# A change to a kernel

A Trainium2 kernel in Tile. Each change is traced through the code before it is run; then its result is given, and at the end why.

## The inputs

From the reference program:

~~~python
D_MODEL = 2048
BATCH = 1
SEQ = 256
DEPTH = 1
N_HEADS = 16
HEAD_DIM = 128
ATT_WIDTH = N_HEADS * HEAD_DIM
MOBA_BLOCK = 256
MOBA_TOPK = 3
QUERY_CHUNK = 32
LRU_WIDTH = D_MODEL
LRU_BLOCKS = 16
LRU_BLOCK_W = LRU_WIDTH // LRU_BLOCKS
CONV_WIDTH = 4
LRU_C = 8.0
D_FF = int(math.ceil(8 * D_MODEL / 3 / 256)) * 256
IN_COLS = 3 * ATT_WIDTH + 2 * LRU_WIDTH + 2 * D_MODEL
SPLIT_POINTS = (ATT_WIDTH, 2 * ATT_WIDTH, 3 * ATT_WIDTH,
                3 * ATT_WIDTH + LRU_WIDTH, 3 * ATT_WIDTH + 2 * LRU_WIDTH,
                3 * ATT_WIDTH + 2 * LRU_WIDTH + D_MODEL)
EPS = 1e-6
NEG_INF = -1e30
kernel_name = "moba_rglru_gated_hybrid"
_drawn_inputs = setup_inputs
def setup_inputs(seed: int = 0) -> dict:
    key = jax.random.key(seed)
    ks = jax.random.split(key, 20)
    L = DEPTH
    nrm = lambda k, shape, fan_in: jax.random.normal(k, shape, jnp.float32) * fan_in ** -0.5
    u = jax.random.uniform(ks[11], (L, LRU_WIDTH), jnp.float32, minval=0.9, maxval=0.999)
    a0 = u ** (1.0 / LRU_C)
    lam = jnp.log(a0) - jnp.log1p(-a0)
    return {
        "x": jax.random.normal(ks[0], (BATCH, SEQ, D_MODEL), jnp.float32),
        "norm1_w": 1.0 + 0.05 * jax.random.normal(ks[1], (L, D_MODEL), jnp.float32),
        "w_in": nrm(ks[2], (L, D_MODEL, IN_COLS), D_MODEL),
        "q_norm_w": 1.0 + 0.05 * jax.random.normal(ks[3], (L, HEAD_DIM), jnp.float32),
        "k_norm_w": 1.0 + 0.05 * jax.random.normal(ks[4], (L, HEAD_DIM), jnp.float32),
        "conv_w": nrm(ks[5], (L, CONV_WIDTH, LRU_WIDTH), CONV_WIDTH),
        "conv_b": 0.01 * jax.random.normal(ks[6], (L, LRU_WIDTH), jnp.float32),
        "w_rg_a": nrm(ks[7], (L, LRU_BLOCKS, LRU_BLOCK_W, LRU_BLOCK_W), LRU_BLOCK_W),
        "b_rg_a": 0.01 * jax.random.normal(ks[8], (L, LRU_WIDTH), jnp.float32),
        "w_rg_x": nrm(ks[9], (L, LRU_BLOCKS, LRU_BLOCK_W, LRU_BLOCK_W), LRU_BLOCK_W),
        "b_rg_x": 0.01 * jax.random.normal(ks[10], (L, LRU_WIDTH), jnp.float32),
        "lru_lambda": lam,
        "w_proj_attn": nrm(ks[12], (L, ATT_WIDTH, D_MODEL), ATT_WIDTH),
        "w_proj_lru": nrm(ks[13], (L, LRU_WIDTH, D_MODEL), LRU_WIDTH),
        "w_out": nrm(ks[14], (L, D_MODEL, D_MODEL), D_MODEL),
        "norm2_w": 1.0 + 0.05 * jax.random.normal(ks[15], (L, D_MODEL), jnp.float32),
        "w_ffn_gate": nrm(ks[16], (L, D_MODEL, D_FF), D_MODEL),
        "w_ffn_up": nrm(ks[17], (L, D_MODEL, D_FF), D_MODEL),
        "w_ffn_down": nrm(ks[18], (L, D_FF, D_MODEL), D_FF),
    }
def setup_inputs(seed=0):
    import zlib
    import numpy as np
    out = dict(_drawn_inputs(seed))
    spreads = {}
    factors = {'q_norm_w': 7.271, 'k_norm_w': 7.168, 'conv_b': 3.803, 'b_rg_a': 64.0, 'b_rg_x': 64.0}
    for name, (base, spread) in spreads.items():
        noise = np.random.default_rng([zlib.crc32(name.encode()), seed]).standard_normal(out[name].shape)
        drawn = base * np.exp(spread * noise) if base else spread * noise
        out[name] = __import__('jax').numpy.asarray(drawn.astype(out[name].dtype))
    for name, factor in factors.items():
        out[name] = (out[name] * factor).astype(out[name].dtype)
    return out
~~~

## The kernel

This version passes the check below.

~~~python
import math
from contextlib import ExitStack
import numpy as np
import concourse.bass as bass
import concourse.tile as tile
from concourse import mybir
from concourse._compat import with_exitstack
F32 = mybir.dt.float32
F32R = mybir.dt.float32r
AF = mybir.ActivationFunctionType
OP = mybir.AluOpType
AX = mybir.AxisListType
P = 128
D = 2048
T = 256
H = 16
HD = 128
DFF = 5632
EPS = 1e-6
CB = 512
KT = 4
NB = D // CB
NF = DFF // CB
SCALE = HD ** -0.5
MASKED = 1e30
V_N1, V_N2, V_CW, V_CB, V_BA, V_BX, V_LAM = 0, 16, 32, 96, 112, 128, 144
V_QN, V_KN = 160, 161
NV = 162
@with_exitstack
def layer(ctx: ExitStack, tc: tile.TileContext, x, xT, vecs, w_in, w_rg_a, w_rg_x,
          w_pa, w_pl, w_out, w_g, w_u, w_d, out):
    nc = tc.nc
    pe, act, dve, pool, sync = nc.tensor, nc.scalar, nc.vector, nc.gpsimd, nc.sync
    const = ctx.enter_context(tc.tile_pool(name="const", bufs=1))
    wp = ctx.enter_context(tc.tile_pool(name="wp", bufs=1))
    arena = ctx.enter_context(tc.tile_pool(name="arena", bufs=1))
    tmp = ctx.enter_context(tc.tile_pool(name="tmp", bufs=1))
    small = ctx.enter_context(tc.tile_pool(name="small", bufs=2))
    dram = ctx.enter_context(tc.tile_pool(name="dram", bufs=1, space=bass.MemoryType.DRAM))
    psum = ctx.enter_context(tc.tile_pool(name="psum", bufs=2, space=bass.MemoryType.PSUM))
    ctx.enter_context(tc.manual_schedule())
    x_rows = x.rearrange("(h p) n -> p h n", p=P)
    xT_rows = xT.rearrange("(k p) t -> p k t", p=P)
    out_rows = out.rearrange("(h p) n -> p h n", p=P)
    pieces = []
    def block_pieces(w, col, nk):
        for k in range(0, nk, KT):
            pieces.append((w, k, col))
    plan = []
    def block(kind, j, w, col, nk):
        plan.append((kind, j, len(pieces), nk // KT))
        block_pieces(w, col, nk)
    for b in range(NB):
        for n, kind in enumerate("qkv"):
            block(kind, b, w_in, n * D + b * CB, D // P)
    for j in range(NB):
        block("ga", j, w_in, 5 * D + j * CB, D // P)
    for j in range(NB):
        block("pa", j, w_pa, j * CB, D // P)
    for b in range(NB):
        block("xr", b, w_in, 3 * D + b * CB, D // P)
        block("yr", b, w_in, 4 * D + b * CB, D // P)
        block("gl", b, w_in, 6 * D + b * CB, D // P)
    for j in range(NB):
        block("pl", j, w_pl, j * CB, D // P)
    for j in range(NB):
        block("wo", j, w_out, j * CB, D // P)
    for j in range(NF):
        block("fg", j, w_g, j * CB, D // P)
        block("fu", j, w_u, j * CB, D // P)
    for j in range(NB):
        block("fd", j, w_d, j * CB, DFF // P)
    raw, parts = {}, {}
    def load(n):
        if n >= len(pieces):
            return
        w, k, c = pieces[n]
        raw[n] = wp.tile([P, KT, CB], F32, name="w_raw", bufs=4)
        src = w[k * P:(k + KT) * P, c:c + CB].rearrange("(k p) n -> p k n", p=P)
        if n == 0:
            return src
        if n > 1:
            sync.dma_start(raw[n], src)
        else:
            for s in range(0, KT, 2):
                sync.dma_start(raw[n][:, s:s + 2], src[:, s:s + 2])
    def halves_of(r, hi, lo):
        act.activation(hi, r, AF.Copy)
        dve.tensor_tensor(lo, r, hi.bitcast(F32), op=OP.subtract)
    def split(n, step=2):
        if n >= len(pieces):
            return
        parts[n] = []
        for s in range(2):
            r = raw[n][:, 2 * s:2 * s + 2, :]
            hi = wp.tile([P, 2, CB], F32R, name="w_hi", bufs=4)
            lo = wp.tile([P, 2, CB], F32R, name="w_lo", bufs=4)
            parts[n].append((hi, lo))
            if step == 2:
                halves_of(r, hi, lo)
        if step == 2:
            del raw[n]
    first = const.tile([P, 1], F32, name="first")
    dve.memset(first, 1.0)
    act.activation(first, first, AF.Copy, scale=first)
    vec = const.tile([P, NV], F32, name="vec")
    sync.dma_start(vec, vecs)
    def v(base, k=0):
        return vec[:, base + k:base + k + 1]
    def act_block(tag, name):
        return arena.tile([P, 2, KT, T], F32R, name=name, tag=tag)
    hT = [act_block(f"h{c}", "hT") for c in range(NB)]
    xc = [tmp.tile([P, KT, T], F32, name="xc", tag=f"t{c}") for c in range(NB)]
    def load_x(c):
        sync.dma_start(xc[c], xT_rows[:, c * KT:(c + 1) * KT, :])
    def scaled_part(dst, src, base, c, k):
        s = v(base, c * KT + k)
        act.activation(dst[:, 0, k, :], src[:, k, :], AF.Copy, scale=s)
        dve.scalar_tensor_tensor(dst[:, 1, k, :], src[:, k, :], s, dst[:, 0, k, :].bitcast(F32),
                                 op0=OP.mult, op1=OP.subtract)
    def scaled_parts(dst, src, base, c):
        for k in range(KT):
            scaled_part(dst, src, base, c, k)
    src0 = load(0)
    for k in range(KT):
        sync.dma_start(xc[0][:, k], xT_rows[:, k, :])
        sync.dma_start(raw[0][:, k], src0[:, k])
    load_x(1)
    load(1)
    load_x(2)
    load(2)
    load_x(3)
    split(0, 1)
    for k in range(KT):
        scaled_part(hT[0], xc[0], V_N1, 0, k)
        hi, lo = parts[0][k // 2]
        halves_of(raw[0][:, k], hi[:, k % 2], lo[:, k % 2])
    del raw[0]
    ones = const.tile([P, P], F32, name="ones")
    ident = const.tile([P, P], F32, name="ident")
    dist = const.tile([P, 3 * P], F32, name="dist")
    mhalf = const.tile([P, 16], F32, name="mhalf")
    pool.memset(ones, 1.0)
    pool.memset(mhalf, -0.5)
    pool.affine_select(ident, ones, pattern=[[-1, P]], base=0, channel_multiplier=1,
                       compare_op=OP.is_equal, fill=0.0)
    pool.iota(dist[:, :P], pattern=[[-1, P]], base=0, channel_multiplier=1,
              allow_small_or_imprecise_dtypes=True)
    pool.iota(dist[:, P:], pattern=[[-1, 2 * P]], base=P, channel_multiplier=1,
              allow_small_or_imprecise_dtypes=True)
    pool.affine_select(dist[:, :P], dist[:, :P], pattern=[[-1, P]], base=0, channel_multiplier=1,
                       compare_op=OP.is_ge, fill=MASKED)
    pool.affine_select(dist[:, P:], dist[:, P:], pattern=[[-1, 2 * P]], base=P, channel_multiplier=1,
                       compare_op=OP.is_ge, fill=MASKED)
    def rsqrt_mean(name, ss, n, width, where=small):
        r = where.tile([P, width], F32, name=name)
        pool.tensor_scalar(r, ss, 1.0 / n, EPS, op0=OP.mult, op1=OP.add)
        pool.tensor_tensor(r, r, mhalf[:, :width], op=OP.pow)
        return r
    st = {}
    def rows_of(r):
        box = const.tile([P, T], F32, name="rb")
        def on_pe():
            t = aux()
            for h in range(2):
                pe.transpose(t[:, h * P:(h + 1) * P], r[:, h:h + 1].to_broadcast([P, P]), ident)
            later(1, lambda: act.activation(box, t[:, :T], AF.Copy))
        later(1, on_pe, True)
        return box
    def square(c, src, tags, name):
        if c == 0:
            st["sq"] = feat_tile(tags[0], "sq", tags[2])
            act.activation(st["sq"], src, AF.Square)
        else:
            q = feat_tile(tags[1], "sqj", tags[2])
            act.activation(q, src, AF.Square)
            dve.tensor_tensor(st["sq"], st["sq"], q, op=OP.add)
        if c == NB - 1:
            norm(name)
    def norm(name):
        sq = st["sq"]
        dve.tensor_tensor(sq[:, 0:2], sq[:, 0:2], sq[:, 2:4], op=OP.add)
        dve.tensor_tensor(sq[:, 0], sq[:, 0], sq[:, 1], op=OP.add)
        def sums():
            t = aux()
            for h in range(2):
                pe.matmul(t[:, h:h + 1], sq[:, 0, h * P:(h + 1) * P], ones[:, 0:1], start=True, stop=True,
                          skip_group_check=True)
            def after():
                ss = const.tile([P, 2], F32, name="ss" + name)
                act.activation(ss, t[:, 0:2], AF.Copy)
                st["rstd" + name] = rsqrt_mean("rstd" + name, ss, D, 2, const)
                st["rb" + name] = rows_of(st["rstd" + name])
            later(1, after)
        later(1, sums, True)
    cpos = const.tile([P, 16], F32, name="cpos")
    cneg = const.tile([P, 16], F32, name="cneg")
    def softplus_consts():
        lam = vec[:, V_LAM:V_LAM + 16]
        a, e, z, z2, q = (const.tile([P, 16], F32, name=f"sp{i}") for i in range(5))
        dve.tensor_scalar(a, lam, -1.0, None, op0=OP.mult)
        dve.tensor_tensor(e, a, lam, op=OP.max)
        act.activation(e, e, AF.Exp, scale=-1.0)
        dve.tensor_scalar(z, e, 2.0, None, op0=OP.add)
        dve.reciprocal(z, z)
        dve.tensor_tensor(z, z, e, op=OP.mult)
        dve.tensor_tensor(z2, z, z, op=OP.mult)
        dve.tensor_scalar(q, z2, 1.0 / 19, None, op0=OP.mult)
        for n in (17, 15, 13, 11, 9, 7, 5, 3):
            dve.scalar_tensor_tensor(q, q, 1.0 / n, z2, op0=OP.add, op1=OP.mult)
        dve.scalar_tensor_tensor(q, q, 1.0, z, op0=OP.add, op1=OP.mult)
        dve.tensor_scalar(a, a, 0.0, None, op0=OP.max)
        dve.scalar_tensor_tensor(a, q, 2.0, a, op0=OP.mult, op1=OP.add)
        dve.tensor_scalar(cpos, a, 8.0, None, op0=OP.mult)
        dve.tensor_scalar(cneg, a, -8.0, None, op0=OP.mult)
    tasks = []
    now = [0]
    order = [0]
    def later(delay, fn, on_pe=False):
        order[0] += 1
        tasks.append((now[0] + delay, order[0], on_pe, fn))
    def run_due():
        due = sorted(t for t in tasks if t[0] <= now[0] and not t[2])
        for t in due:
            tasks.remove(t)
            t[3]()
        due = sorted(t for t in tasks if t[0] <= now[0] and t[2])
        if due:
            tasks.remove(due[0])
            due[0][3]()
    def aux():
        return psum.tile([P, 2 * CB], F32, name="aux", tag="aux", bufs=1)
    def transposed(src):
        t = aux()
        tv = t.rearrange("p (k h t) -> p k h t", k=KT, h=2)
        for k in range(KT):
            for h in range(2):
                pe.transpose(tv[:, k, h, :], src[:, h, k * P:(k + 1) * P], ident)
        return t
    def parts_of(dst, src):
        act.activation(dst[:, 0], src, AF.Copy)
        later(1, lambda: dve.tensor_tensor(dst[:, 1], src, dst[:, 0].bitcast(F32), op=OP.subtract))
    def gather(acc, dst, then):
        def half(g):
            d = dst[:, 2 * g:2 * g + 2]
            act.activation(d, acc[g][:, :, 1, :], AF.Copy)
            dve.tensor_tensor(d, acc[g][:, :, 0, :], d, op=OP.add)
        later(0, lambda: half(0))
        later(1, lambda: (half(1), then()))
    def half_tile(tag, name, pool_=None, **kw):
        return (pool_ or tmp).tile([P, 2, CB], F32, name=name, tag=tag, **kw)
    def rows(r):
        return r[:, None, :].to_broadcast([P, KT, T])
    def feat(t):
        return t.rearrange("p (k t) -> p k t", k=KT)
    def feat_tile(tag, name, pool_=None):
        return (pool_ or tmp).tile([P, KT, T], F32, name=name, tag=tag)
    attT, lruT, merged, h2T, mid = [], [], [], [], []
    heads = {}
    def qk_done(kind, b, acc):
        def evac():
            s = half_tile("t0" if kind == "q" else "t1", kind + "s")
            for h in range(2):
                act.activation(s[:, h], acc[:, h], AF.Copy, scale=st["rstd1"][:, h:h + 1])
            sq = half_tile("m8", "sq", arena)
            dve.tensor_tensor(sq, s, s, op=OP.mult)
            ss = small.tile([P, 8], F32, name="ss")
            dve.tensor_reduce(ss, sq.rearrange("p h (n d) -> p (h n) d", d=HD), axis=AX.X, op=OP.add)
            r = rsqrt_mean("rq", ss, HD, 8)
            def scale():
                sv = s.rearrange("p h (n d) -> p (h n) d", d=HD)
                dve.tensor_tensor(sv, sv, r[:, :, None].to_broadcast([P, 8, HD]), op=OP.mult)
                def on_pe():
                    t = transposed(s)
                    def after():
                        d = arena.tile([P, KT, T], F32, name=kind + "T", tag="m4" if kind == "q" else "m5")
                        act.activation(d.rearrange("p k t -> p (k t)"), t, AF.Copy,
                                       scale=v(V_QN if kind == "q" else V_KN))
                        heads[kind, b] = d
                        if kind == "k":
                            scores(b)
                    later(1, after)
                later(1, on_pe, True)
            later(1, scale)
        later(3 if kind == "q" and b == 0 else 1, evac)
    def v_done(b, acc):
        def evac():
            s = half_tile(f"m{9 + b % 2}", "vs", arena)
            for h in range(2):
                act.activation(s[:, h], acc[:, h], AF.Copy, scale=st["rstd1"][:, h:h + 1])
            heads["v", b] = s
        later(1, evac)
    def scores(b):
        box = {}
        def on_pe(pair):
            qT, kT = heads["q", b], heads["k", b]
            t = aux().rearrange("p (a n) -> p a n", a=2)
            for a in range(2):
                hd = 2 * pair + a
                pe.matmul(t[:, a, :P], qT[:, hd, :P], kT[:, hd, :P], start=True, stop=True)
                pe.matmul(t[:, a, P:3 * P], qT[:, hd, P:], kT[:, hd, :], start=True, stop=True,
                          skip_group_check=True)
            def after():
                if pair == 0:
                    box["z"] = arena.tile([P, KT, 3 * P], F32, name="z", tag="m6")
                z = box["z"]
                for a in range(2):
                    hd = 2 * pair + a
                    slope = 2.0 ** (-8.0 * (KT * b + hd + 1) / H)
                    dve.scalar_tensor_tensor(z[:, hd], dist, -slope / SCALE, t[:, a, :3 * P],
                                             op0=OP.mult, op1=OP.add)
                if pair == 1:
                    mx = small.tile([P, 2, KT], F32, name="mx")
                    dve.tensor_reduce(mx[:, 0], z[:, :, :P], axis=AX.X, op=OP.max)
                    dve.tensor_reduce(mx[:, 1], z[:, :, P:], axis=AX.X, op=OP.max)
                    dve.tensor_scalar(mx, mx, -SCALE, None, op0=OP.mult)
                    later(1, lambda: exps(z, mx))
            later(1, after)
        def exps(z, mx):
            sums = small.tile([P, 2, KT], F32, name="sums")
            for hd in range(KT):
                for h, sl in ((0, slice(0, P)), (1, slice(P, 3 * P))):
                    act.activation(z[:, hd, sl], z[:, hd, sl], AF.Exp, bias=mx[:, h, hd:hd + 1],
                                   scale=SCALE, accum_out=sums[:, h, hd:hd + 1])
            later(1, lambda: normal(z, sums))
        def normal(z, sums):
            dve.reciprocal(sums, sums)
            for hd in range(KT):
                for h, sl in ((0, slice(0, P)), (1, slice(P, 3 * P))):
                    dve.tensor_scalar(z[:, hd, sl], z[:, hd, sl], sums[:, h, hd:hd + 1], None, op0=OP.mult)
            later(1, lambda: turn(z, 0), True)
            later(1, lambda: turn(z, 1), True)
        def turn(z, pair):
            t = aux().rearrange("p (a n) -> p a n", a=2)
            for a in range(2):
                hd = 2 * pair + a
                pe.transpose(t[:, a, :P], z[:, hd, :P], ident)
                pe.transpose(t[:, a, P:2 * P], z[:, hd, P:2 * P], ident)
                pe.transpose(t[:, a, 2 * P:3 * P], z[:, hd, 2 * P:], ident)
            def after():
                if pair == 0:
                    box["pT"] = arena.tile([P, KT, 3 * P], F32, name="pT", tag="m7")
                act.activation(box["pT"][:, 2 * pair:2 * pair + 2], t[:, :, :3 * P], AF.Copy)
                if pair == 1:
                    later(0, values, True)
            later(1, after)
        def values():
            pT, vs = box["pT"], heads["v", b]
            t = aux()
            tv = t.rearrange("p (k t) -> p k t", k=KT)
            for hd in range(KT):
                c = slice(hd * HD, (hd + 1) * HD)
                pe.matmul(tv[:, hd, :], vs[:, 0, c], pT[:, hd, :T], start=True, stop=False,
                          skip_group_check=True)
                pe.matmul(tv[:, hd, P:], vs[:, 1, c], pT[:, hd, T:], start=False, stop=True,
                          skip_group_check=True)
            def after():
                d = act_block(f"m{b}", "attT")
                parts_of(d, tv)
                attT.append(d)
            later(1, after)
        later(1, lambda: on_pe(0), True)
        later(1, lambda: on_pe(1), True)
    sg = {}
    def gate_of(s, delay=1):
        dve.tensor_tensor(s, s, rows(st["rb1"]), op=OP.mult)
        later(delay, lambda: act.activation(s, s, AF.Sigmoid))
    def gate_of(s, acc):
        for h in range(2):
            act.activation(s[:, h], acc[:, h], AF.Sigmoid, scale=st["rstd1"][:, h:h + 1])
    def ga_done(j, acc):
        if j % 2 == 0:
            sg["pair"] = arena.tile([P, 2, 2, CB], F32, name="s", tag=f"m{8 + j // 2}")
        sg[j] = sg["pair"][:, j % 2]
        later(0, lambda: gate_of(sg[j], acc))
    def pa_done(j, acc):
        later(0, lambda: dve.tensor_tensor(sg[j], acc, sg[j], op=OP.mult))
    def gl_done(j, acc):
        if j < 2:
            s = (lru["u"], lru["h"])[j][:, 1].rearrange("p k t -> p (k t)")
            s = s.rearrange("p (h n) -> p h n", h=2)
        else:
            s = half_tile(f"t{2 * j - 3}", "sl")
        sg["l", j] = s
        later(0, lambda: gate_of(s, acc))
    def pl_done(j, acc):
        t = half_tile(f"t{j % 2 * 2}", "pl")
        def evac():
            dve.tensor_tensor(t, acc, sg["l", j], op=OP.mult)
            dve.tensor_tensor(t, t, sg[j], op=OP.add)
            later(1, turn, True)
        def turn():
            merged.append(act_block(f"m{j}", "merged"))
            a = transposed(t).rearrange("p (k t) -> p k t", k=KT)
            later(1, lambda: halves_of(a, merged[j][:, 0], merged[j][:, 1]))
        later(0, evac)
    lru = {}
    def xr_done(b, acc):
        wg = tmp.tile([P, 2, KT, P], F32, name="wg", tag="t0")
        for i, w in enumerate((w_rg_a, w_rg_x)):
            sync.dma_start(wg[:, i], w[KT * b:KT * b + KT].rearrange("n c d -> c n d"))
        if b == 0:
            lru["u"] = arena.tile([P, 2, KT, T], F32, name="u", tag="m0")
            lru["h"] = arena.tile([P, 2, KT, T], F32, name="hs", tag="m10")
        u, hs = lru["u"][:, 0], lru["h"][:, 0]
        xp = arena.tile([P, KT, T + 4], F32, name="xp", tag="m3")
        dve.memset(xp[:, :, 0:3], 0.0)
        xv = xp[:, :, 3:T + 3]
        def scaled():
            dve.tensor_tensor(xv, xv, rows(st["rb1"]), op=OP.mult)
            conv(0)
            later(1, lambda: conv(1))
        def conv(g):
            for n in (2 * g, 2 * g + 1):
                f = KT * b + n
                dve.tensor_scalar(u[:, n], xp[:, n, 0:T], v(V_CW, f), v(V_CB, f), op0=OP.mult, op1=OP.add)
                for k in range(1, 4):
                    dve.scalar_tensor_tensor(u[:, n], xp[:, n, k:k + T], v(V_CW + 16 * k, f), u[:, n],
                                             op0=OP.mult, op1=OP.add)
            if g == 1:
                later(1, lambda: gate(0), True)
                later(1, lambda: gate(1), True)
        def gate(i):
            t = aux()
            for n in range(KT):
                pe.matmul(t[:, n * T:(n + 1) * T], wg[:, i, n, :], u[:, n, :], start=True, stop=True,
                          skip_group_check=True)
            def after():
                if i == 0:
                    lru["g"] = arena.tile([P, 2, KT, T], F32, name="ri", tag="m1")
                g = lru["g"]
                for n in range(KT):
                    act.activation(g[:, i, n], t[:, n * T:(n + 1) * T], AF.Sigmoid,
                                   bias=v((V_BA, V_BX)[i], KT * b + n))
                if i == 1:
                    later(1, lambda: decay(g))
            later(1, after)
        def decay(g):
            at = arena.tile([P, 2, KT, T], F32, name="at", tag="m2")
            for n in range(KT):
                f = KT * b + n
                act.activation(at[:, 0, n], g[:, 0, n], AF.Exp, scale=cneg[:, f:f + 1])
                act.activation(at[:, 1, n], g[:, 0, n], AF.Tanh, scale=cpos[:, f:f + 1])
            later(1, lambda: factor(g, at))
        def factor(g, at):
            dve.tensor_tensor(g[:, 0], at[:, 0], at[:, 0], op=OP.mult)
            dve.scalar_tensor_tensor(at[:, 1], g[:, 0], 1.0, at[:, 1], op0=OP.add, op1=OP.mult)
            dve.tensor_tensor(u, u, g[:, 1], op=OP.mult)
            later(1, lambda: act.activation(at[:, 1], at[:, 1], AF.Sqrt))
            later(2, lambda: scan(at))
        def scan(at):
            dve.tensor_tensor(u, u, at[:, 1], op=OP.mult)
            for n in range(KT):
                dve.tensor_tensor_scan(hs[:, n], at[:, 0, n], u[:, n], 0.0, OP.mult, OP.add)
        gather(acc, xv, scaled)
    def yr_done(b, acc):
        s = feat_tile("t2", "yr")
        def then():
            dve.tensor_tensor(s, s, rows(st["rb1"]), op=OP.mult)
            later(2, lambda: act.activation(s, s, AF.Gelu_apprx_tanh))
            later(5, product)
        def product():
            dve.tensor_tensor(s, s, lru["h"][:, 0], op=OP.mult)
            lruT.append(act_block(f"m{4 + b}", "lruT"))
            later(1, lambda: halves_of(s, lruT[b][:, 0], lruT[b][:, 1]))
        gather(acc, s, then)
    x1d = dram.tile([P, NB, 2, CB], F32, name="x1d")
    ss2 = const.tile([P, 2, NB], F32, name="ss2")
    res = {}
    def residual(j, src):
        res[j] = half_tile(f"t{j % 2}", "xb")
        sync.dma_start(res[j], src)
    def wo_done(j, acc):
        xb = res[j]
        def evac():
            dve.tensor_tensor(xb, acc, xb, op=OP.add)
            pool.dma_start(x1d[:, j], xb)
            later(1, turn, True)
        def turn():
            a = transposed(xb).rearrange("p (k t) -> p k t", k=KT)
            def after():
                h2T.append(act_block(f"h{j}", "h2T"))
                scaled_parts(h2T[j], a, V_N2, j)
                later(1, squares)
            later(1, after)
        def squares():
            q = half_tile("t2", "sqj")
            for h in range(2):
                act.activation(q[:, h], xb[:, h], AF.Square, accum_out=ss2[:, h, j:j + 1])
            if j == NB - 1:
                s = const.tile([P, 2], F32, name="ss2s")
                dve.tensor_reduce(s, ss2, axis=AX.X, op=OP.add)
                st["rstd2"] = rsqrt_mean("rstd2", s, D, 2, const)
        later(0, evac)
    ff = {}
    def fg_done(j, acc):
        g = half_tile(f"t{j % 2}", "fg")
        def evac():
            s = half_tile("t2", "fs")
            for h in range(2):
                r = st["rstd2"][:, h:h + 1]
                act.activation(s[:, h], acc[:, h], AF.Sigmoid, scale=r)
                dve.scalar_tensor_tensor(g[:, h], acc[:, h], r, s[:, h], op0=OP.mult, op1=OP.mult)
            ff[j] = g
        later(0, evac)
    def fu_done(j, acc):
        u = half_tile("t3", "fu")
        def evac():
            for h in range(2):
                dve.scalar_tensor_tensor(u[:, h], acc[:, h], st["rstd2"][:, h:h + 1], ff[j][:, h],
                                         op0=OP.mult, op1=OP.mult)
            later(1, turn, True)
        def turn():
            mid.append(act_block(f"m{j}", "mid"))
            a = transposed(u).rearrange("p (k t) -> p k t", k=KT)
            later(1, lambda: halves_of(a, mid[j][:, 0], mid[j][:, 1]))
        later(0, evac)
    def fd_done(j, acc):
        xb = res[j]
        def evac():
            dve.tensor_tensor(xb, acc, xb, op=OP.add)
            sync.dma_start(out_rows[:, :, j * CB:(j + 1) * CB], xb)
        later(0, evac)
    def last_evac(acc, h):
        xb = res[NB - 1]
        for g in range(2):
            c = slice(g * CB // 2, (g + 1) * CB // 2)
            dve.tensor_tensor(xb[:, h, c], acc[:, h, c], xb[:, h, c], op=OP.add)
            (sync, act)[g].dma_start(out_rows[:, h, (NB - 1) * CB + c.start:(NB - 1) * CB + c.stop], xb[:, h, c])
    left = {"pa": attT, "pl": lruT, "wo": merged, "fg": h2T, "fu": h2T, "fd": mid}
    done = {"q": lambda b, a: qk_done("q", b, a), "k": lambda b, a: qk_done("k", b, a), "v": v_done,
            "ga": ga_done, "pa": pa_done, "xr": xr_done, "yr": yr_done, "gl": gl_done, "pl": pl_done,
            "wo": wo_done, "fg": fg_done, "fu": fu_done, "fd": fd_done}
    def tokens_first(acc, a, n, first, last, hs=range(2)):
        for k in range(KT):
            hi, lo = (p[:, k % 2, :] for p in parts[n][k // 2])
            for h in hs:
                ah, al = (a[:, s, k, h * P:(h + 1) * P] for s in range(2))
                o = acc[:, h, :]
                pe.matmul(o, ah, hi, start=(first and k == 0), stop=False)
                pe.matmul(o, ah, lo, start=False, stop=False)
                pe.matmul(o, al, hi, start=False, stop=(last and k == KT - 1))
    def features_first(acc, a, n, first, last):
        for g in range(2):
            for k in range(KT):
                for f in (2 * g, 2 * g + 1):
                    hi, lo = (p[:, k % 2, f * P:(f + 1) * P] for p in parts[n][k // 2])
                    o = acc[g][:, f % 2]
                    start, stop = first and k == 0, last and k == KT - 1
                    pe.matmul(o, hi, a[:, :, k, :], start=start, stop=False, skip_group_check=True)
                    pe.matmul(o[:, 0, :], lo, a[:, 0, k, :], start=False, stop=stop, skip_group_check=True)
    for kind, j, n0, count in plan:
        rows_first = kind not in ("xr", "yr")
        if rows_first:
            acc = psum.tile([P, 2, CB], F32, name="acc", tag="acc", bufs=3)
        else:
            acc = [psum.tile([P, 2, 2, T], F32, name="acc", tag="acc", bufs=3) for g in range(2)]
        src = left.get(kind, hT)
        for i in range(count):
            n = n0 + i
            load(n + 3)
            if 0 < n + 1 < NB:
                scaled_parts(hT[n + 1], xc[n + 1], V_N1, n + 1)
            split(n + 1)
            first, last = i == 0, i == count - 1
            if i == count - 2 and kind == "wo":
                residual(j, x_rows[:, :, j * CB:(j + 1) * CB])
            if i == count - 2 and kind == "fd":
                residual(j, x1d[:, j])
            if n == len(pieces) - 1:
                for h in range(2):
                    tokens_first(acc, src[i], n, first, last, [h])
                    last_evac(acc, h)
                break
            if rows_first:
                tokens_first(acc, src[i], n, first, last)
            else:
                features_first(acc, src[i], n, first, last)
            del parts[n]
            if n < NB:
                square(n, xc[n], ("m8", "m9", arena), "1")
            if n == 48:
                softplus_consts()
            if last:
                done[kind](j, acc)
            run_due()
            now[0] += 1
    while tasks:
        run_due()
        now[0] += 1
_INS = ["x", "xT", "vecs", "w_in", "w_rg_a", "w_rg_x", "w_proj_attn", "w_proj_lru", "w_out",
        "w_ffn_gate", "w_ffn_up", "w_ffn_down"]
def kernel(**inputs):
    import concourse.bacc as bacc
    from concourse.bass_utils import run_bass_kernel_spmd
    a = {k: np.asarray(v) for k, v in inputs.items()}
    def cols(v):
        return v.reshape(-1, P).T
    given = {
        "x": a["x"][0],
        "xT": a["x"][0].T,
        "vecs": np.concatenate(
            [cols(a["norm1_w"][0]), cols(a["norm2_w"][0])]
            + [cols(a["conv_w"][0, k]) for k in range(4)]
            + [cols(a[k][0]) for k in ("conv_b", "b_rg_a", "b_rg_x", "lru_lambda", "q_norm_w", "k_norm_w")],
            axis=1),
    }
    for k in _INS[3:]:
        given[k] = a[k][0]
    nc = bacc.Bacc("TRN2", target_bir_lowering=False, num_devices=1)
    arrays, args = {}, []
    for name in _INS:
        arr = np.ascontiguousarray(given[name])
        arrays[f"in_{name}"] = arr
        args.append(nc.dram_tensor(f"in_{name}", arr.shape, mybir.dt.from_np(arr.dtype), kind="ExternalInput").ap())
    args.append(nc.dram_tensor("out_0", (T, D), F32, kind="ExternalOutput").ap())
    with tile.TileContext(nc) as tc:
        layer(tc, *args)
    r = run_bass_kernel_spmd(nc, [arrays], core_ids=[0])
    return np.ascontiguousarray(r.results[0]["out_0"]).reshape(1, T, D)
~~~

## The check

Each version is built for the chip and then run in the instruction-level simulator with its race detector on. The run must end, and the outputs must be finite and agree with the reference within bounds. A version can fail by a data race, a semaphore race, a deadlock, NaN or inf, wrong values, a read of memory that it has not written, or a refusal by the build. The simulator fills memory that was never written with NaN and refuses most reads of bytes that still belong to an earlier tile. Tile gives a tile its slot at its first write; tiles of one tag take their slots in the order in which the code first writes them, while other ready work may be reordered; a deadlock over slots is found when the kernel is built.

## Change 1, to the kernel above

~~~diff
--- before.py
+++ after.py
@@ -23,6 +23,7 @@
 NF = DFF // CB
 SCALE = HD ** -0.5
 MASKED = 1e30
+SEVEN = (0, 2, 4, 6, 8)
 V_N1, V_N2, V_CW, V_CB, V_BA, V_BX, V_LAM = 0, 16, 32, 96, 112, 128, 144
 V_QN, V_KN = 160, 161
 NV = 162
@@ -68,8 +69,12 @@
     for j in range(NF):
         block("fg", j, w_g, j * CB, D // P)
         block("fu", j, w_u, j * CB, D // P)
-    for j in range(NB):
-        block("fd", j, w_d, j * CB, DFF // P)
+    steps = [[1, 0, 3, 2, 5, 4, 7, 6, 9, 8, 10], list(range(NF))]
+    down0 = len(pieces)
+    for g in range(2):
+        for j in steps[g]:
+            for c in range(2):
+                pieces.append((w_d, j * KT, (2 * g + c) * CB))
     raw, parts = {}, {}
     def load(n):
         if n >= len(pieces):
@@ -465,6 +470,7 @@
             later(1, lambda: halves_of(s, lruT[b][:, 0], lruT[b][:, 1]))
         gather(acc, s, then)
     x1d = dram.tile([P, NB, 2, CB], F32, name="x1d")
+    cd = dram.tile([P, len(SEVEN), 2, 4, 2, P], F32, name="cd")
     ss2 = const.tile([P, 2, NB], F32, name="ss2")
     res = {}
     def residual(j, src):
@@ -513,24 +519,167 @@
         def turn():
             mid.append(act_block(f"m{j}", "mid"))
             a = transposed(u).rearrange("p (k t) -> p k t", k=KT)
-            later(1, lambda: halves_of(a, mid[j][:, 0], mid[j][:, 1]))
+            def after():
+                halves_of(a, mid[j][:, 0], mid[j][:, 1])
+                if j in SEVEN:
+                    combos(a)
+            later(1, after)
+        def combos(a):
+            t = arena.tile([P, 4, 2, P], F32, name="cs", tag="m9")
+            c = arena.tile([P, 2, 4, 2, P], F32R, name="cp", tag="m10")
+            q = [[a[:, 2 * g:2 * g + 2, h * P:(h + 1) * P] for g in range(2)] for h in range(2)]
+            act.activation(t[:, 3], q[1][0], AF.Copy)
+            dve.tensor_tensor(t[:, 0], t[:, 3], q[1][1], op=OP.subtract)
+            dve.tensor_tensor(t[:, 1], t[:, 0], q[0][0], op=OP.subtract)
+            dve.tensor_tensor(t[:, 2], q[0][0], t[:, 3], op=OP.subtract)
+            dve.tensor_tensor(t[:, 3], q[0][1], t[:, 1], op=OP.add)
+            halves_of(t, c[:, 0], c[:, 1])
+            pool.dma_start(cd[:, SEVEN.index(j)], c.bitcast(F32))
         later(0, evac)
-    def fd_done(j, acc):
-        xb = res[j]
-        def evac():
-            dve.tensor_tensor(xb, acc, xb, op=OP.add)
-            sync.dma_start(out_rows[:, :, j * CB:(j + 1) * CB], xb)
-        later(0, evac)
-    def last_evac(acc, h):
-        xb = res[NB - 1]
+    M1, P5, M7, M6, M2, P4, M3, E = range(8)
+    def down():
+        forms = []
+        used = set()
+        bank, xs = {}, {}
+        def new_banks(g):
+            for two in ((M2, P4), (M3, E), (M1, P5)):
+                t = psum.tile([P, 2, CB], F32, name="acc", tag="acc", bufs=3)
+                bank[g, two[0]], bank[g, two[1]] = t[:, 0], t[:, 1]
+        def aux_banks(g):
+            t = aux().rearrange("p (a n) -> p a n", a=2)
+            bank[g, M7], bank[g, M6] = t[:, 0], t[:, 1]
+        def load_x(g):
+            for c in range(2):
+                residual(2 * g + c, x1d[:, 2 * g + c])
+        def x_of(g, h, c):
+            return res[2 * g + c][:, h]
+        combo = {}
+        def load_combo(n):
+            seq = [(g, j) for g in range(2) for j in steps[g] if j in SEVEN]
+            if n < len(seq):
+                t = arena.tile([P, 2, 4, 2, P], F32R, name="cp", tag=f"h{n % 3}")
+                pool.dma_start(t.bitcast(F32), cd[:, SEVEN.index(seq[n][1])])
+                combo[seq[n]] = t
+        def quarter(j, h, f):
+            return lambda p, k: mid[j][:, p, 2 * f + k, h * P:(h + 1) * P]
+        def sum_of(g, j, n):
+            return lambda p, k: combo[g, j][:, p, n, k]
+        box = {}
+        seven_count = [0]
         for g in range(2):
-            c = slice(g * CB // 2, (g + 1) * CB // 2)
-            dve.tensor_tensor(xb[:, h, c], acc[:, h, c], xb[:, h, c], op=OP.add)
-            (sync, act)[g].dma_start(out_rows[:, h, (NB - 1) * CB + c.start:(NB - 1) * CB + c.stop], xb[:, h, c])
-    left = {"pa": attT, "pl": lruT, "wo": merged, "fg": h2T, "fu": h2T, "fd": mid}
+            for s, j in enumerate(steps[g]):
+                n = down0 + 2 * (g * NF + s)
+                def q(r, c, n=n):
+                    return raw[n + c][:, 2 * r:2 * r + 2, :]
+                if j in SEVEN:
+                    def sum1(q=q):
+                        box["e"] = arena.tile([P, 2, CB], F32, name="e", tag="h3")
+                        dve.tensor_tensor(box["e"], q(0, 0), q(0, 1), op=OP.add)
+                    def sum2(q=q):
+                        dve.tensor_tensor(q(0, 1), q(0, 1), q(1, 1), op=OP.add)
+                    def sum3(q=q):
+                        dve.tensor_tensor(q(0, 0), q(0, 0), q(0, 1), op=OP.add)
+                    def sum4(q=q):
+                        dve.tensor_tensor(box["e"], q(1, 0), q(0, 0), op=OP.add)
+                    f = [[None, lambda q=q: q(0, 0), [(M1, quarter(j, 0, 0))]],
+                         [sum1, lambda: box["e"], [(P5, sum_of(g, j, 0))]],
+                         [sum2, lambda q=q: q(0, 1), [(M7, sum_of(g, j, 2))]],
+                         [sum3, lambda q=q: q(0, 0), [(M6, sum_of(g, j, 1))]],
+                         [None, lambda q=q: q(1, 0), [(M2, quarter(j, 0, 1))]],
+                         [sum4, lambda: box["e"], [(P4, quarter(j, 1, 1))]],
+                         [None, lambda q=q: q(1, 1), [(M3, sum_of(g, j, 3))]]]
+                else:
+                    f = [[None, lambda q=q, r=r, c=c: q(r, c),
+                          [((M2, M3)[c], quarter(j, 0, r)), ((P4, E)[c], quarter(j, 1, r))]]
+                         for c in range(2) for r in range(2)]
+                for x in f:
+                    forms.append([g, s, j, *x, x is f[0], x is f[-1]])
+        def ahead(i):
+            if i < len(forms) and forms[i][3]:
+                forms[i][3]()
+        split_of = {}
+        def split_form(i):
+            if i >= len(forms):
+                return
+            g, s, j, _, w, _, is_first, is_last = forms[i]
+            ahead(i + 1)
+            hi = wp.tile([P, 2, CB], F32R, name="w_hi", bufs=4)
+            lo = wp.tile([P, 2, CB], F32R, name="w_lo", bufs=4)
+            halves_of(w(), hi, lo)
+            split_of[i] = (hi, lo)
+            if is_last:
+                n = down0 + 2 * (g * NF + s)
+                load(n + 4)
+                load(n + 5)
+        def products(i):
+            g, s, j, _, _, prods, is_first, is_last = forms[i]
+            hi, lo = split_of.pop(i)
+            for m, left in prods:
+                o = bank[g, m]
+                for k in range(2):
+                    ah, al = left(0, k), left(1, k)
+                    start = (g, m) not in used
+                    used.add((g, m))
+                    pe.matmul(o, ah, hi[:, k], start=start, stop=False, skip_group_check=True)
+                    pe.matmul(o, ah, lo[:, k], start=False, stop=False, skip_group_check=True)
+                    pe.matmul(o, al, hi[:, k], start=False, stop=False, skip_group_check=True)
+        def tt(o, a, b, op=OP.add):
+            dve.tensor_tensor(o, a, b, op=op)
+        def combine(g):
+            b = {m: bank[g, m] for m in range(8)}
+            x11, x12, x21, x22 = (x_of(g, h, c) for h in range(2) for c in range(2))
+            t = arena.tile([P, 2, CB], F32, name="u23", tag="h3")
+            m1, u = t[:, 0], t[:, 1]
+            act.activation(m1, b[M1], AF.Copy)
+            tt(u, b[M6], m1)
+            tt(x12, b[P5], x12)
+            tt(x22, b[P5], x22)
+            tt(x12, x12, u, OP.subtract)
+            tt(u, b[M7], u)
+            tt(x11, x11, m1)
+            tt(x21, x21, u)
+            tt(x22, x22, u, OP.subtract)
+        def finish(g, which):
+            for n, (m, h, c) in enumerate(which):
+                x = x_of(g, h, c)
+                tt(x, bank[g, m], x)
+                (sync if n % 2 == 0 else act).dma_start(
+                    out_rows[:, h, (2 * g + c) * CB:(2 * g + c + 1) * CB], x)
+        last_seven = [max(s for s, j in enumerate(steps[g]) if j in SEVEN) for g in range(2)]
+        state = {"split": 0}
+        def advance(upto):
+            while state["split"] <= upto:
+                split_form(state["split"])
+                state["split"] += 1
+        advance(1)
+        yield
+        for i in range(len(forms)):
+            g, s, j, _, _, _, is_first, is_last = forms[i]
+            if is_first and s == 0:
+                new_banks(g)
+            if is_first and s == 1 - g:
+                aux_banks(g)
+            if i == 0:
+                for n in range(3):
+                    load_combo(n)
+            if is_first and g == 0 and s in (2, 6):
+                load_x(s // 6)
+            advance(i + 3)
+            products(i)
+            if is_last and j in SEVEN:
+                seven_count[0] += 1
+                load_combo(seven_count[0] + 2)
+            if is_last and s == last_seven[g]:
+                combine(g)
+            yield
+            if g == 1 and s == NF - 1 and i == len(forms) - 3:
+                finish(1, [(M2, 0, 0), (P4, 1, 0)])
+            if s == NF - 1 and is_last:
+                finish(g, ([] if g else [(M2, 0, 0), (P4, 1, 0)]) + [(M3, 0, 1), (E, 1, 1)])
+    left = {"pa": attT, "pl": lruT, "wo": merged, "fg": h2T, "fu": h2T}
     done = {"q": lambda b, a: qk_done("q", b, a), "k": lambda b, a: qk_done("k", b, a), "v": v_done,
             "ga": ga_done, "pa": pa_done, "xr": xr_done, "yr": yr_done, "gl": gl_done, "pl": pl_done,
-            "wo": wo_done, "fg": fg_done, "fu": fu_done, "fd": fd_done}
+            "wo": wo_done, "fg": fg_done, "fu": fu_done}
     def tokens_first(acc, a, n, first, last, hs=range(2)):
         for k in range(KT):
             hi, lo = (p[:, k % 2, :] for p in parts[n][k // 2])
@@ -561,17 +710,14 @@
             load(n + 3)
             if 0 < n + 1 < NB:
                 scaled_parts(hT[n + 1], xc[n + 1], V_N1, n + 1)
-            split(n + 1)
+            if n + 1 < down0:
+                split(n + 1)
+            else:
+                last_stage = down()
+                next(last_stage)
             first, last = i == 0, i == count - 1
             if i == count - 2 and kind == "wo":
                 residual(j, x_rows[:, :, j * CB:(j + 1) * CB])
-            if i == count - 2 and kind == "fd":
-                residual(j, x1d[:, j])
-            if n == len(pieces) - 1:
-                for h in range(2):
-                    tokens_first(acc, src[i], n, first, last, [h])
-                    last_evac(acc, h)
-                break
             if rows_first:
                 tokens_first(acc, src[i], n, first, last)
             else:
@@ -585,6 +731,10 @@
                 done[kind](j, acc)
             run_due()
             now[0] += 1
+    load(down0 + 3)
+    for _ in last_stage:
+        run_due()
+        now[0] += 1
     while tasks:
         run_due()
         now[0] += 1
~~~

### Trace

1. The hunks in order.
 - `SEVEN` names the five pieces done with seven products.
 - The "fd" blocks leave `plan`; `pieces` gains 44 entries from `down0`, in two passes g of 11 steps with two column blocks each.
 - `cd` is a new DRAM tile [P,5,2,4,2,P].
 - `fu_done` gains `combos`: arena tags m9 and m10, aux PSUM, a DMA into `cd`.
 - `fd_done` and `last_evac` go. `down()` is a generator using acc (3 tiles of 2 banks), aux, raw, w_hi/w_lo, h0..h3 and `res` (t0, t1).
 - The main loop starts `down()` at n = down0-1, loses the fd residual and last-piece branches, and runs `last_stage` afterwards. The body of `residual` is not altered.

2. Algebra. Is the seven-product scheme right? `combos` gives t0 = A21-A22, t1 = t0-A11, t2 = A11-A21, t3 = A12+t1. The sums give e = B11+B12, then q01 = B12+B22, q00 = B11+B12+B22, e = B21+q00. With u = M6+M1, x12 gets P5-u+M3 = A11·B12 + A12·B22. After u += M7, u = A21·B11 - A22(B11+B12+B22), so x21 gets u+P4 = A21·B11 + A22·B21, and x22 gets P5-u = A21·B12 + A22·B22. x11 gets M1+M2. The plain steps add into M2, M3, P4 and E for the four outputs. All four quarters agree.

3. Do the in-place sums overwrite a value too early? `split_form(i)` runs `ahead(i + 1)` before its own `halves_of`. Form 0: sum1 reads q00 and q01, then q00 is split. Form 1: sum2 rewrites q01, then e is split. Form 2: sum3 rewrites q00, already split for M1. Form 4: sum4 rewrites e, already split. Form 6 splits the untouched q11. Each value is consumed before its overwrite.

4. Raw slots, bufs=4. Trip down0-1 loads down0+2, and `load(down0 + 3)` follows the main loop. `advance(1)` needs only raw[down0] (forms (c0,r0),(c0,r1)). Form 3 is the last of step 0 and loads down0+4 and down0+5 after both raw tiles of that step have been read. Later steps repeat this. It closes at `if is_last:`.

5. w_hi/w_lo, bufs=4. At trip down0-1, parts[n] holds two and `advance(1)` takes two. At i=0, `advance(3)` takes two more, after the last fu matmuls in code order. From then on, forms i..i+3 make four. It closes.

6. PSUM. acc is 3×4 KiB and aux 4 KiB: all eight banks, as before. Each product has its own bank, and `start = (g, m) not in used` sends first_mm once per bank, so no group clears another's bits (the Trainium skill, PSUM page: the zero region is the bank). stop is never set; that page says last_mm has no observable effect, and `skip_group_check=True` is given. In pass 0, turn(10) uses aux after i=0, its evacuation comes after i=1, and `aux_banks(0)` is called at i=4, after both. In pass 1, M1 is written first, into a slot freed by `combine(0)`; M2 and M3 come after `finish(0, ...)`. No bank wait points forward in the code.

7. Operand rules. In `combos` each VectorE op has one PSUM input: t[:, 3] is copied to SBUF first. In `combine` and `finish`, each op reads one bank and one SBUF tile. DMAs touch SBUF and DRAM only. `c.bitcast(F32)` and `t.bitcast(F32)` avoid a cast, and the pool queue could cast anyway. Whether the builder accepts a DMA-written float32r operand is not stated by the Trainium skill; the bytes stored were rounded by `halves_of`.

8. Arena tags. cs is 4 KiB in m9, cp 8 KiB in m10; both tags already hold 8 KiB blocks. mid[9] and mid[10] come after combos(8). Combo loads go to h0..h2 at i=0, after the last h2T reads; load n=3 takes h0 after the first combo's products. e takes h3 from `split_form(4)`, at i=1. No growth and no early reuse. Each `cd` entry is written for its j in fu before the load reads it.

9. The residual tiles. Which slots do they take? `res[j] = half_tile(f"t{j % 2}", "xb")` in `tmp`, which is `tc.tile_pool(name="tmp", bufs=1)`. So res[0] and res[2] share the one t0 slot, and res[1] and res[3] the one t1 slot. The line `if is_first and g == 0 and s in (2, 6): load_x(s // 6)` calls `load_x(0)` at step 2 and `load_x(1)` at step 6, both in pass 0.
 - Step 2: t0 and t1 were last held by fg tiles, read by fu_done(10) before. res[0] and res[1] get their slots.
 - Step 6: `sync.dma_start(res[j], src)` is the first write of res[2], which needs t0.
 - Are res[0] and res[1] finished by then? Pass 0 reads and writes them in `combine(0)`, at `s == last_seven[g]`; steps[0] has sevens at s = 1, 3, 5, 7, 9, so that is step 9. `finish(0, ...)` touches them again and stores them after step 10. Neither has been issued at step 6.

10. Can the wait be met? The release of res[0] depends on all its accessors, the last being the output DMAs of `finish(0, ...)`. Those with n even (M2 and M3) are `sync` DMAs, behind the stopped res[2] DMA. So are the weight loads: the last form of step 6 calls `load(n + 4)` and `load(n + 5)` for step 8, also on sync and after the stopped write. Without them step 8 has no raw data, step 9 and `combine(0)` are never reached, and t0 is never freed. This is a cycle: res[2] write → release of res[0] → combine and finish → weights behind the res[2] write.

11. Could reordering break the cycle? It would need the res[2] write to slip behind the pass-0 output stores on the same queue. The kernel enters `tc.manual_schedule()`, and the printed code gives no sign that this moves a DMA past later ones on its queue. The old path was safe: res[j] was loaded at `i == count - 2` of block j, after fd_done(j-2).

12. Rest. The early `finish(1, [(M2, 0, 0), (P4, 1, 0)])` comes after form (c0,r1) of j=10, when both banks are complete, and `combine(1)` runs at step 8. It closes.

13. Weighing. Values, banks and weight slots hold. The one definite fault is that `load_x(1)` asks for t0 and t1 while pass 0 still has uses of their only slots ahead. It is a slot wait on later work, not stale data, because Tile holds the new tile until the old one is released. The forecast is a deadlock found at build; the remaining doubts are a scheduler that defers the write and an unseen builder rule on the float32r loads.

Verdict before the run: it deadlocks (chance of passing: 12 in 100).

### Result

The version deadlocked.

~~~text
DeadlockException: Deadlock detected!
Tile xb_10668 (needed by I-10669, InstDMACopy from kernel.py::478) is waiting for a slot of tag 't0' of pool 'tmp' (bufs=1); all of that tag's slots are held by xb_10366.
Tile cp_10968 (needed by I-10969, InstDMACopy from kernel.py::561) is waiting for a slot of tag 'h1' of pool 'arena' (bufs=1); all of that tag's slots are held by cp_10517.
If the tiles on a line above must be live at the same time, raise bufs= for their tag or give some of them another tag.
  line 767, in kernel: with tile.TileContext(nc) as tc:
~~~

## Trying a fix

Steps 9 and 10 found it: `xb_10668`, wanting `t0`, is `res[2]` from `load_x(1)`, and the holder `xb_10366` is `res[0]`, unfinished until `finish(0, ...)`. `cp_10968` likely only waits behind that stop: its `h1` holder feeds products that need the blocked weights.

~~~diff
--- before.py
+++ after.py
@@ -663,6 +663,6 @@
                 for n in range(3):
                     load_combo(n)
-            if is_first and g == 0 and s in (2, 6):
-                load_x(s // 6)
+            if is_first and s == 2:
+                load_x(g)
             advance(i + 3)
             products(i)
~~~

Pass 1 now asks for `t0` and `t1` at its own step 2, after `finish(0, ...)` has issued the pass 0 stores, and well before `combine(1)` at step 8. No tile or byte is added, and the moved load in pass 1 adds to later weight loads only a wait on stores already issued. The combo slots turn over in order too. What remains is a fault the build stopped short of, chiefly in the `float32r` tiles filled by DMA. Chance of passing: 85 in 100.

The patched version passed the check.

The passing run confirms that moving `load_x(g)` to step 2 of each pass cures the cycle, and that the DMA-filled `float32r` tiles are accepted; nothing was run on a chip. The patch gives up loading res[2] and res[3] during pass 0. The other place to mend is the tag: t2 and t3 are free by then, though no run shown tests them.

## Why change 1 failed

The deciding rule is that a tag with `bufs=1` holds one tile until that tile's last use is done, so the first write of the tag's next tile must not stand, in its engine's queue, ahead of work that the release depends on. It comes from `residual`, from the pool's `bufs=1` and from the message. Before the change, block j loaded at `i == count - 2`, after `fd_done(j-2)` had been called.

On a chip. The build stops while the instructions are being ordered, so no program exists and nothing reaches a chip.

The trace in hindsight. Steps 9 and 10 decided it, and their finding holds.

Step 9 has one false detail: "t0 and t1 were last held by fg tiles, read by fu_done(10) before". With `f"t{j % 2}"`, fg 10 holds t0 and fg 9 holds t1, so t1's tile was read by fu_done(9). The finding is unaffected.

Step 7 is false where it says that in `combine` and `finish` "each op reads one bank and one SBUF tile". In `combine`, `act.activation(m1, b[M1], AF.Copy)` reads only a bank, and four ops, such as `tt(x12, x12, u, OP.subtract)` and `tt(x11, x11, m1)`, read two SBUF operands and no bank. Its sentence on `combos` is also too wide: the subtraction inside `halves_of(t, c[:, 0], c[:, 1])` is a VectorE op with no PSUM input. No op reads two banks, so its conclusion holds.

Step 11 rested on unseen `manual_schedule` behaviour; the result settles that the cycle was not reordered away. Step 7's open point, DMA into a float32r tile, is closed for the check by the patched version, which keeps it.

To carry over. When a change makes two passes overlap by prefetching the second pass's tiles, list each tag's slots and the last reader of the current holder. If no slot of the tag is free, the order is fixed as by `manual_schedule` here, and the last reader of each slot's holder is queued behind the prefetch on the same engine, or depends on work that is, the build deadlocks.
